# A change to a kernel

A Trainium2 kernel in raw Bass. Each change is traced through the code before it is run; then its result is given, and at the end why.

## The inputs

From the reference program:

~~~python
D_MODEL = 1024
BATCH = 1
SEQ = 256
DEPTH = 2
CHUNK = 64
MEM_LEN = 256
EPS = 1e-6
ROPE_THETA = 10000.0
MIX_WIDTH = D_MODEL // 2
A_HEAD_DIM = 64
A_HEADS = MIX_WIDTH // A_HEAD_DIM
A_KV_HEADS = A_HEADS // 4
A_WINDOW = 128
A_WIN_CHUNKS = A_WINDOW // CHUNK
B_BLOCK = 128
B_GROUPS = 4
B_GROUP_DIM = MIX_WIDTH // B_GROUPS
C_GROUPS = 8
C_CONV = 3
N_BRANCH = 3
X_HEADS = 4
X_HEAD_DIM = D_MODEL // X_HEADS
N_GROUPS = 4
EXPERTS_PER_GROUP = 8
N_EXPERTS = N_GROUPS * EXPERTS_PER_GROUP
TOP_K = 2
EXPERT_FF = D_MODEL // 2
MOE_BLOCK = 128
IN_WIDTHS = (A_HEADS * A_HEAD_DIM, A_KV_HEADS * A_HEAD_DIM, A_KV_HEADS * A_HEAD_DIM,
             MIX_WIDTH, MIX_WIDTH, MIX_WIDTH, MIX_WIDTH, MIX_WIDTH, N_BRANCH * D_MODEL)
IN_TOTAL = (A_HEADS + 2 * A_KV_HEADS) * A_HEAD_DIM + 5 * MIX_WIDTH + N_BRANCH * D_MODEL
kernel_name = 'hybrid_chunk_causal_swa_gmlp_shortconv_hmoe'
_drawn_inputs = setup_inputs
def setup_inputs(seed: int = 0) -> dict:
    key = jax.random.key(seed)
    ks = jax.random.split(key, 27)
    L, D = DEPTH, D_MODEL
    def nrm(k, shape, scale):
        return jax.random.normal(k, shape, jnp.float32) * scale
    return {
        'x': nrm(ks[0], (BATCH, SEQ, D), 1.0),
        'mem': nrm(ks[1], (BATCH, MEM_LEN, D), 1.0),
        'positions': jnp.broadcast_to(jnp.arange(SEQ, dtype=jnp.int32), (BATCH, SEQ)),
        'mix_norm': 1.0 + nrm(ks[2], (L, D), 0.05),
        'w_in': nrm(ks[3], (L, D, IN_TOTAL), D ** -0.5),
        'b_gate': nrm(ks[4], (L, N_BRANCH * D), 0.1),
        'attn_sinks': nrm(ks[5], (L, A_HEADS), 0.5),
        'gmlp_ln_g': 1.0 + nrm(ks[6], (L, MIX_WIDTH), 0.05),
        'gmlp_ln_b': nrm(ks[7], (L, MIX_WIDTH), 0.02),
        'gmlp_w_s': nrm(ks[8], (L, B_GROUPS, B_BLOCK, B_BLOCK), B_BLOCK ** -0.5),
        'gmlp_b_s': 1.0 + nrm(ks[9], (L, B_GROUPS, B_BLOCK), 0.1),
        'conv_w': nrm(ks[10], (L, C_CONV, MIX_WIDTH), C_CONV ** -0.5),
        'w_branch': nrm(ks[11], (L, N_BRANCH, MIX_WIDTH, D), MIX_WIDTH ** -0.5),
        'w_out': nrm(ks[12], (L, D, D), D ** -0.5),
        'xattn_norm': 1.0 + nrm(ks[13], (L, D), 0.05),
        'mem_norm': 1.0 + nrm(ks[14], (L, D), 0.05),
        'w_xq': nrm(ks[15], (L, D, D), D ** -0.5),
        'w_xkv': nrm(ks[16], (L, D, 2 * D), D ** -0.5),
        'w_xo': nrm(ks[17], (L, D, D), D ** -0.5),
        'ffn_norm': 1.0 + nrm(ks[18], (L, D), 0.05),
        'w_router_group': nrm(ks[19], (L, D, N_GROUPS), D ** -0.5),
        'b_router_group': nrm(ks[20], (L, N_GROUPS), 0.01),
        'w_router_expert': nrm(ks[21], (L, D, N_EXPERTS), D ** -0.5),
        'b_router_expert': nrm(ks[22], (L, N_EXPERTS), 0.01),
        'w_expert_in': nrm(ks[23], (L, N_EXPERTS, D, 2 * EXPERT_FF), D ** -0.5),
        'w_expert_out': nrm(ks[24], (L, N_EXPERTS, EXPERT_FF, D), EXPERT_FF ** -0.5),
        'final_norm': 1.0 + nrm(ks[25], (D,), 0.05),
    }
def setup_inputs(seed=0):
    import zlib
    import numpy as np
    out = dict(_drawn_inputs(seed))
    spreads = {}
    factors = {'attn_sinks': 8.0,
     'xattn_norm': 3.108,
     'mem_norm': 3.115,
     'b_router_expert': 2.929,
     'b_router_group': 3.493}
    for name, (base, spread) in spreads.items():
        noise = np.random.default_rng([zlib.crc32(name.encode()), seed]).standard_normal(out[name].shape)
        drawn = base * np.exp(spread * noise) if base else spread * noise
        out[name] = __import__('jax').numpy.asarray(drawn.astype(out[name].dtype))
    for name, factor in factors.items():
        out[name] = (out[name] * factor).astype(out[name].dtype)
    return out
~~~

## The kernel

This version passes the check below. Parts that the changes do not touch are left out, as marked.

~~~python
from contextlib import ExitStack
import numpy as np
import concourse.bass as bass
from concourse import mybir
F32 = mybir.dt.float32
F32R = mybir.dt.float32r
I32 = mybir.dt.int32
ALU = mybir.AluOpType
ACT = mybir.ActivationFunctionType
AX = mybir.AxisListType
P = 128
D = 1024
T = 256
L = 2
KC = D // P
TB = T // P
# ... lines 17 to 26 left out
UNIT = 4096
SPARE = (3, 3)
EI = 8
TURNS = NE // EI
ROW_MIX, ROW_GATE, ROW_CONV, ROW_XN, ROW_MN, ROW_FF, ROW_FIN = 0, 8, 32, 44, 52, 60, 68
ROWS = 76
C_ID, C_TRI, C_ROT, C_SWAP, C_RSW, C_INV, C_IOTA, C_IDX, C_THR, C_END = 0, 128, 256, 384, 512, 640, 641, 897, 898, 905
KV_UNITS = ["xk0", "xk1", "xv0", "xv1"]
# ... lines 35 to 37 left out
def plan_units():
    number, first_expert, pieces, at = {}, [], [], 0
    for layer in range(L):
# ... lines 41 to 57 left out
KV_JOBS = [("xk", 4), ("xv", 4)]
KV_LOAD_BEHIND = (15, 36, 54, 72)
KV_CAST_IN = (7, 13, 19, 25)
KV_PIECE_IN = (8, 9, 14, 15, 20, 21, 26, 27)
# ... lines 62 to 68 stand in the diff
        order += jobs(layer + 1, KV_JOBS) if layer + 1 < L else []
    order += jobs(L, [("norm0", 1), ("out", 4)])
    bank_of = {"xo": (0, 1, 4, 0), "htok": (5, 7, 2, 3), "router": 6, "moe": None, "place": 4, "start": 6, "table": 6}
    plan, used, at, held = {}, [0] * 8, 0, 0
    for key in order:
        early = key[0] > 0 and key[1] in ("xk", "xv")
        bank = 6 if early else bank_of.get(key[1], at % 8)
# ... lines 76 to 85 left out
        at = bank + 1
# ... lines 87 to 105 left out
def trunk(nc, A, out):
    with ExitStack() as ctx:
        def sb(name, shape, dt=F32):
# ... lines 109 to 111 left out
        def placed(name, shape, dt=F32):
            at = -(-nc.sbuf_base // 32) * 32
# ... lines 114 to 119 left out
        hT, hT_at = placed("hT", [P, KC, T])
# ... lines 121 to 123 left out
        psum = ctx.enter_context(nc.psum_tensor("banks", [P, 8, 512], F32))
        cst = sb("cst", [P, C_END])
        ones = sb("ones", [P, P])
        cosT = sb("cosT", [P, T])
        sinT = sb("sinT", [P, T])
        vec = sb("vec", [P, L, ROWS])
        sinks = sb("sinks", [P, L, 8])
        rbias = sb("rbias", [P, L, NG + NE])
        bs = sb("bs", [1, 512])
        stat = sb("stat", [P, 512])
        small = sb("small", [P, 96])
# ... lines 135 to 140 stand in the diff
        wsT = sb("wsT", [P, 4, P])
        tabi = sb("tabi", [1, 2 * 16 + 1], I32)
        zero = sb("zero", [P, P])
        mhat_dram = nc.dram_tensor("mhat", (P, KC * T), F32).ap()
        kv_dram = nc.dram_tensor("kv", (L, 2, P, KC * T), F32).ap()
        ident = cst[:, C_ID:C_ID + P]
# ... lines 147 to 172 left out
        next_mhat = over("next_mhat", whi_at, 2 * (UNIT // 2), KC, T, dt=F32)
        next_hi = over("next_hi", hT_at, 0, KC, T)
        next_lo = over("next_lo", whi_at, 2 * (UNIT // 2), KC, T)
        spare_lo = over("spare_lo", spare_at, 0, UNIT)
        m_lo = over("m_lo", arena_at, 2048, KC, T)
        m_hi = over("m_hi", arena_at, 4480, KC, T)
        k_made = region(6528, KC, T)
        v_made = region(0, TB, D)
        mem_raw = region(6528, TB, D)
        x_raw = region(8576, TB, D)
# ... lines 183 to 188 stand in the diff
        cb = region(1024, MC, T)
        merged = region(0, KC, T)
        merged_lo = over("merged_lo", arena_at, 0, KC, T)
        vtok = region(2048, 3, P)
        uT = region(2432, MC, T)
        yb_lo = over("yb_lo", arena_at, 2432, MC, T)
        vg = region(3456, TB, MW)
# ... lines 196 to 239 left out
            return r if r < R else r + SPARE[layer]
        bank_free = [sem(f"bank_free{i}") for i in range(8)]
        S = {n: sem(n) for n in (
            "acc_ready", "units_used", "act_step", "dve_step", "pool_step", "x_loaded", "mem_loaded", "cst_loaded", "small_loaded", "rows_loaded",
# ... lines 244 to 251 stand in the diff
        def moe_sems(tag):
            return {n: sem(f"{n}_{tag}") for n in (
                "sel_ready", "sel_used", "swt_turned", "swt_ready", "gathered", "xe_ready", "gu_ready", "silu_ready",
                "hid_ready", "hidT_ready", "y_done", "y_copied")}
        main_sems = moe_sems("main")
        extra_sems = [dict(moe_sems(f"extra{i}"), loaded=sem(f"extra_loaded{i}"), used=sem(f"extra_used{i}")) for i in range(L)]
# ... lines 258 to 273 left out
        def job_begin(pe, layer, name, i=0):
            bank, _, before = JOB[layer, name, i]
            if before:
                pe.wait_ge(bank_free[bank], before)
            return psum[:, bank, :]
        def job_wait(eng, layer, name, i=0):
            bank, ready, _ = JOB[layer, name, i]
            eng.wait_ge(S["acc_ready"], ready)
            return psum[:, bank, :]
        def free(layer, name, i=0):
            return bank_free[JOB[layer, name, i][0]]
        block = ctx.enter_context(nc.Block())
        @block.sync
        def _(sp):
# ... lines 288 to 303 left out
            def slot_is_free(u):
# ... lines 305 to 310 left out
                if before:
                    layer, name = before[0]
                    sp.wait_ge(S["acc_ready"], piece_job(layer, name, 0 if name == "kv" else 1)[1])
                else:
                    layer = max(i for i in range(L) if FIRST_EXPERT[i] <= u - R)
                    sp.wait_ge(S["units_used"], 3 * NE * layer + unit_at(layer, u - R - FIRST_EXPERT[layer]) + 1)
            def load_dense(layer, name):
                u = UNIT_NO[layer, name]
                src = source(layer, name)
                slot_is_free(u)
# ... lines 321 to 333 stand in the diff
                    load_dense(layer, name)
                    if name == "xq0":
                        w1 = A["w_expert_in"][layer].rearrange("e (h p k) n -> e h p (k n)", h=2, p=P)
                        if layer:
                            sp.wait_ge(S["acc_ready"], piece_job(layer, KV_UNITS[-1], 1)[1])
                        sp.dma_start(spare_units[0], w1[R // 3, R % 3]).then_inc(spare_loaded[0], 16)
                u0 = FIRST_EXPERT[layer]
                w1 = A["w_expert_in"][layer].rearrange("e (h p k) n -> e h p (k n)", h=2, p=P)
                w2 = A["w_expert_out"][layer].rearrange("e (p k) n -> e p (k n)", p=P)
                def expert_unit(place, e, x, loaded):
                    src = w1[bass.ds(e, 1), x] if x < 2 else w2[bass.ds(e, 1)]
                    sp.dma_start(place, src.squeeze(0)).then_inc(loaded, 16)
# ... lines 346 to 352 left out
                for n in range(R):
                    ring_unit(n)
                    if n == R - 1 and SPARE[layer] > 1:
                        sp.wait_ge(S["acc_ready"], piece_job(layer, "xo1", 1)[1])
                        spare_load(1)
                        sp.wait_ge(S["ssq_ready"], 4 * (layer + 1))
# ... lines 359 to 362 left out
                def next_kv_load(j):
                    name = KV_UNITS[j]
                    if j:
                        sp.wait_ge(S["acc_ready"], piece_job(layer + 1, KV_UNITS[j - 1], 1)[1])
                    else:
                        sp.wait_ge(S["mhat_stored"], 16)
                        sp.dma_start(next_mhat.rearrange("p a b -> p (a b)"), mhat_dram).then_inc(S["mhat_loaded"], 16)
                    sp.dma_start(spare_unit[:, :].rearrange("p (k n) -> p k n", k=KC), source(layer + 1, name)).then_inc(S["next_kv_loaded"], 16)
# ... lines 371 to 375 left out
                else:
                    with sp.Fori(0, TURNS - 1) as turn:
                        for n in range(head + R, head + R + 3 * EI):
                            _, slot = expert_place(layer, n)
                            sp.wait_ge(S["units_used"], turn * (3 * EI) + (3 * NE * layer + n - R + 1))
# ... lines 381 to 387 left out
                sp.sem_inc(X["used"], 1)
                sp.wait_ge(S["table_ready"], layer + 1)
                count = sp.value_load(tabi[0:1, 32:33], min_val=0, max_val=XB)
                with sp.If(count > 0):
                    with sp.Fori(0, count) as k:
                        e = sp.value_load(tabi[0:1, bass.ds(k, 1)], min_val=0, max_val=NE - 1)
                        sp.wait_ge(X["used"], k + 1)
# ... lines 395 to 398 left out
                sp.wait_ge(X["used"], count + 1)
                for x in range(3) if layer + 1 < L else []:
                    sp.sem_inc(slot_loaded[(u1 + x) % R], 16)
            for i in range(4):
                sp.wait_ge(S["out_ready"], i + 1)
                sp.dma_start(out[0].rearrange("(t p) d -> t p d", p=P)[i % 2, :, (i // 2) * 512:(i // 2) * 512 + 512],
                             arena[:, i * 512:(i + 1) * 512]).then_inc(S["stored"], 16)
            sp.wait_ge(S["stored"], 64)
        @block.gpsimd
        def _(pool):
            pool.memset(ones[:, :], 1.0).then_inc(S["pool_step"], 1)
        @block.scalar
        def _(act):
            steps = [0]
            def link(ins):
                steps[0] += 1
                ins.then_inc(S["act_step"], 1)
                act.wait_ge(S["act_step"], steps[0])
            def post(ins, stage):
                link(ins)
                act.sem_inc(S[stage], 1)
            split = [0]
            def split_to(layer, unit, half, ahead=2):
                while split[0] <= ahead_of(layer, unit, half, ahead):
                    n = split[0]
                    key = PIECES[n]
                    early = lambda piece: piece[0] > 0 and piece[1] in KV_UNITS
                    if early(key):
                        j = KV_UNITS.index(key[1])
                        act.wait_ge(S["next_kv_loaded"], 16 * (j + 1))
                        if j == 0:
                            act.wait_ge(S["units_used"], 3 * NE * (key[0] - 1) + R + 3)
                        else:
                            act.wait_ge(S["acc_ready"], piece_job(*PIECES[n - 2])[1])
                    else:
                        u = UNIT_NO[key[:2]]
                        act.wait_ge(slot_loaded[u % R], 16 * (u // R + 1))
                        if n >= HI:
                            before = PIECES[n - HI]
                            act.wait_ge(S["acc_ready"], piece_job(*((before[0], KV_UNITS[-1], 1) if early(before) else before))[1])
# ... lines 439 to 444 stand in the diff
            act.dma_start(rbias[:, :, NG:], A["b_router_expert"].unsqueeze(0).broadcast_to([P, L, NE])).then_inc(S["small_loaded"], 16)
            two = lambda acc: acc.rearrange("p (c t) -> p c t", c=2)
            def evac(layer, name, i, dst, signal, func=None, view=two):
                src = view(job_wait(act, layer, name, i))
                post(act.copy(dst, src) if func is None else act.activation(dst, src, func), signal)
                act.sem_inc(free(layer, name, i), 1)
            def root(no, layer, name):
# ... lines 452 to 458 stand in the diff
                    post(act.activation(hT[:, 2 * (j % 2):2 * (j % 2) + 2, :], two(acc), ACT.Square, accum_out=ssq[:, j:j + 1]), "ssq_ready")
                act.wait_ge(S["ssq_biased"], layer + 1)
                for tb in range(TB):
                    post(act.activation(rms_tok[:, tb:tb + 1], ssq[:, 2 + tb:3 + tb], ACT.Sqrt, bias=ssq_bias[:, tb:tb + 1],
                                        scale=1.0 / D), "rms_ready")
                n_x[0] += 1
            def x_squares():
                for i in range(4):
                    act.wait_ge(S["x_ready"], 4 * n_x[0] + i + 1)
                    post(act.activation(hT[:, 2 * i:2 * i + 2, :], xT[:, 2 * i:2 * i + 2, :], ACT.Square), "sq_ready")
                n_x[0] += 1
            def x_root(layer, name):
                root(n_norm[0], layer, name)
                n_norm[0] += 1
            def x_high():
                for i in range(4):
                    act.wait_ge(S["h_full"], 4 * (n_norm[0] - 1) + i + 1)
                    post(act.copy(h_hi[:, 2 * i:2 * i + 2, :], hT[:, 2 * i:2 * i + 2, :]), "h_high")
            def x_norm(layer, name, split_high):
                x_squares()
                x_root(layer, name)
                if split_high:
# ... lines 481 to 519 stand in the diff
            for layer in range(L):
                if layer:
                    split_to(layer, "q", 0)
                    x_norm(layer, "norm0", True)
                    act.wait_ge(S["stage_stored0"], 64)
                    act.wait_ge(S["stage_stored1"], 64)
                act.dma_start(wsr[:, :, :], A["gmlp_w_s"][layer].rearrange("g i j -> i g j")).then_inc(S["ws_loaded"], 16)
                act.dma_start(lnt[:, 0, :], A["gmlp_ln_g"][layer:layer + 1].broadcast_to([P, MW])).then_inc(S["ln_loaded"], 16)
                act.dma_start(lnt[:, 1, :], A["gmlp_ln_b"][layer:layer + 1].broadcast_to([P, MW])).then_inc(S["ln_loaded"], 16)
                act.dma_start(bs[0:1, :], A["gmlp_b_s"][layer].rearrange("g i -> (g i)").unsqueeze(0)).then_inc(S["ln_loaded"], 16)
                for l in range(L) if layer == 0 else ():
                    act.dma_start(gff[:, l, :].rearrange("p (h k) -> p h k", h=2),
                                  A["ffn_norm"][l].rearrange("(h p k) -> p h k", h=2, p=P)).then_inc(S["gff_loaded"], 16)
                act.dma_start(wr[:, :, 0:NG], A["w_router_group"][layer].rearrange("(k p) n -> p k n", p=P)).then_inc(S["wr_loaded"], 16)
                act.dma_start(wr[:, :, NG:], A["w_router_expert"][layer].rearrange("(k p) n -> p k n", p=P)).then_inc(S["wr_loaded"], 16)
# ... lines 535 to 569 left out
                for i in range(2):
                    acc = job_wait(act, layer, "pv", i)
# ... lines 572 to 580 left out
                for h in range(2):
                    for i in range(3):
                        for j in range(2):
                            split_to(layer, f"gate{i}{h}", j)
                            acc = job_wait(act, layer, f"gate{i}{h}", j)
                            if n >= 2:
                                act.wait_ge(S["sig_used"], n - 1)
                            for c in range(2):
                                col = ROW_GATE + i * KC + h * 4 + j * 2 + c
                                link(act.activation(sig[:, j, c * T:(c + 1) * T], acc[:, c * T:(c + 1) * T], ACT.Sigmoid,
                                                    bias=vec[:, layer, col:col + 1]))
                            act.sem_inc(free(layer, f"gate{i}{h}", j), 1)
                            act.sem_inc(S["sig_ready"], 1)
# ... lines 594 to 597 left out
                for i in range(4):
# ... lines 599 to 601 left out
                    act.wait_ge(S["merged_full"], 4 * layer + i + 1)
                    post(act.copy(h_hi[:, 2 * i:2 * i + 2, :], merged[:, 2 * i:2 * i + 2, :]), "merged_high")
                act.wait_ge(S["acc_ready"], JOB[layer, "br21", 1][1])
                act.wait_ge(S["merged_high"], 4 * layer + 4)
                act.wait_ge(S["merged_ready"], 4 * layer + 4)
                act.wait_ge(S[("k_stored", "stage_stored0")[layer]], (16, 64)[layer])
                act.wait_ge(S[("v_stored", "stage_stored1")[layer]], (16, 64)[layer])
                act.dma_start(kxT.rearrange("p a b -> p (a b)"), kv_dram[layer, 0]).then_inc(S["kv_loaded"], 16)
                act.dma_start(vx.rearrange("p a b -> p (a b)"), kv_dram[layer, 1]).then_inc(S["kv_loaded"], 16)
# ... lines 611 to 616 left out
                def turned(i):
                    hp, tb = i // 2, i % 2
                    acc = job_wait(act, layer, "xpt", i)
# ... lines 620 to 622 left out
                    act.sem_inc(free(layer, "xpt", i), 1)
                    act.sem_inc(S["xprobT_ready"], 1)
# ... lines 625 to 637 left out
                for i in range(4):
# ... lines 639 to 641 left out
                    acc = job_wait(act, layer, "xpv", i)
# ... lines 643 to 648 left out
                for j in range(4):
                    half, tb = j // 2, j % 2
                    acc = job_wait(act, layer, "htok", j)
                    post(act.activation(htok_hi[:, tb, half * 512:half * 512 + 512].rearrange("t (k p) -> t k p", k=4),
                                        acc.rearrange("t (p k) -> t k p", k=4), ACT.Copy, scale=rstd_tok[:, tb:tb + 1]), "htok_high")
                def router_exps():
                    act.wait_ge(S["r_shift"], layer + 1)
                    link(act.activation(rt[:, 20, 0:8], rt[:, 20, 0:8], ACT.Exp))
                    post(act.activation(rt[:, 21, 0:2], rt[:, 21, 0:2], ACT.Exp), "r_exp")
                    link(act.activation(small[:, 58:59], small[:, 95:96], ACT.Silu))
                router_exps()
                def next_kv(n):
# ... lines 661 to 667 stand in the diff
                        i = KV_PIECE_IN.index(n)
                        kind, i = i // 4, i % 4
                        stage = lnt[:, i % 2, :]
                        stored = S[f"stage_stored{i % 2}"]
                        if kind or i >= 2:
                            act.wait_ge(stored, 16 * (2 * kind + i // 2))
                        evac(layer + 1, ("xk", "xv")[kind], i, two(stage), "kv_made")
                        if kind == 0:
                            act.dma_start(kv_dram[layer + 1, 0][:, i * 512:(i + 1) * 512], stage).then_inc(stored, 16)
                        else:
                            act.dma_start(kv_dram[layer + 1, 1].rearrange("p (t d) -> p t d", t=TB)[:, :, i * 256:(i + 1) * 256],
                                          two(stage)).then_inc(stored, 16)
                act.wait_ge(S["gff_loaded"], 32)
                def experts(Q, turn, ne, after=lambda e: None):
                    n0 = turn * ne
                    for k in range(KC):
                        act.wait_ge(Q["gathered"], turn * 4 + (k // 2 + 1))
                        act.activation(xTe[:, k, 0:ne * SL], psum[:, (7, 5)[k // 2 % 2], k % 2 * T:k % 2 * T + ne * SL], ACT.Copy,
                                       scale=gff[:, layer, k:k + 1]).then_inc(Q["xe_ready"], 1)
                    for e in range(ne):
# ... lines 688 to 690 left out
                        act.copy(swt[:, e, :], psum[:, 7, 0:T]).then_inc(Q["swt_ready"], 1)
# ... lines 692 to 709 left out
        def _(dve):
            steps = [0]
            def link(ins):
                steps[0] += 1
                ins.then_inc(S["dve_step"], 1)
                dve.wait_ge(S["dve_step"], steps[0])
            def post(ins, stage):
                link(ins)
                dve.sem_inc(S[stage], 1)
            split = [0]
            def split_to(layer, unit, half, ahead=2):
                while split[0] <= ahead_of(layer, unit, half, ahead):
                    key = PIECES[split[0]]
                    dve.wait_ge(S["w_high"], split[0] + 1)
                    post(dve.tensor_tensor(piece_view(w_lo, *key), piece_view(ring, *key), high_view(*key).bitcast(F32),
                                           ALU.subtract), "w_split")
                    split[0] += 1
            def bc(v, n):
                return v.unsqueeze(2).broadcast_to([P, v.shape[1], n])
            two = lambda acc: acc.rearrange("p (c t) -> p c t", c=2)
            flat = lambda v: v.rearrange("p a b -> p (a b)")
            post(dve.memset(zero[:, :], 0.0), "zero_ready")
            post(dve.memset(small[:, 95:96], EPS), "eps_ready")
            n_norm, n_high, n_x, n_sum = [0], [0], [4], [0]
            def pair_sums(*pairs):
                for i in pairs:
# ... lines 736 to 742 stand in the diff
                link(dve.reciprocal(rstd, std))
                for i in range(5):
                    for k in (2 * i, 2 * i + 1) if i < 4 else ():
                        ins = dve.scalar_tensor_tensor(hT[:, k, :], xT[:, k, :], vec[:, layer, col + k:col + k + 1], rstd,
                                                       ALU.mult, ALU.mult)
                        if k % 2:
                            post(ins, "h_full")
                    if split_low and i:
                        n_high[0] += 1
                        dve.wait_ge(S["h_high"], n_high[0])
                        part = slice(2 * i - 2, 2 * i)
                        post(dve.tensor_tensor(h_lo[:, part, :], hT[:, part, :], h_hi[:, part, :].bitcast(F32), ALU.subtract), "h_ready")
# ... lines 755 to 778 stand in the diff
                link(dve.tensor_copy(ang, posrow[:, :]))
                link(dve.tensor_scalar(ang, ang, inv, None, ALU.mult))
                C1, C2 = 6.28125, 0.0019350051879882812
                C3 = 2 * np.pi - C1 - C2
                for dst, ahead in ((sinT[:, :], 0.0), (cosT[:, :], 0.25)):
                    link(dve.tensor_scalar(turns_f, ang, 1.0 / (2 * np.pi), ahead, ALU.mult, ALU.add))
# ... lines 785 to 796 left out
            def add_x(layer, name, i):
                acc = job_wait(dve, layer, name, i)
                dst = xT[:, 2 * i:2 * i + 2, :]
                post(dve.tensor_tensor(dst, dst, two(acc), ALU.add), "x_ready")
                dve.sem_inc(free(layer, name, i), 1)
# ... lines 802 to 808 stand in the diff
                if layer == 0:
                    dve.wait_ge(S["k_stored"], 16)
                    dve.wait_ge(S["v_stored"], 16)
                link(dve.memset(kbd[:, :, :, :], 0.0))
# ... lines 813 to 815 left out
                cos2 = cosT[:, :].unsqueeze(1).broadcast_to([P, 2, T])
# ... lines 817 to 819 left out
                for i in range(3):
                    acc = two(job_wait(dve, layer, "rot", i))
                    link(dve.tensor_tensor(tmp, acc, sin2, ALU.mult))
                    dve.sem_inc(free(layer, "rot", i), 1)
# ... lines 824 to 828 left out
                    else:
                        swapped = job_wait(dve, layer, "rot", 3)
                        link(dve.tensor_tensor(kraw[:, 0, :], kraw[:, 0, :], cosT[:, :], ALU.mult))
                        link(dve.tensor_tensor(kraw[:, 1, :], swapped[:, 0:T], cosT[:, :], ALU.mult))
                        dve.sem_inc(free(layer, "rot", 3), 1)
# ... lines 834 to 837 left out
                    dve.sem_inc(S["qk_ready"], 1)
# ... lines 839 to 842 left out
                for i in range(4):
                    g, p = i // 2, i % 2
                    acc = job_wait(dve, layer, "s", i).rearrange("p (h k) -> p h k", h=4)
# ... lines 846 to 852 left out
                    dve.sem_inc(free(layer, "s", i), 1)
                    dve.sem_inc(S["s_shifted"], 1)
# ... lines 855 to 878 left out
                job_wait(dve, layer, "pt", 3)
# ... lines 880 to 913 left out
                def merged_part(i):
                    dve.wait_ge(S["merged_high"], 4 * layer + i + 1)
                    part = slice(2 * i, 2 * i + 2)
# ... lines 917 to 940 left out
                            dve.sem_inc(S["sig_used"], 1)
                            if i == 2:
                                dve.sem_inc(S["merged_full"], 1)
# ... lines 944 to 954 left out
                def shift(i):
# ... lines 956 to 961 left out
                    dve.sem_inc(free(layer, "xs", i), 1)
                    dve.sem_inc(S["xs_shifted"], 1)
                def scale(i):
# ... lines 965 to 969 left out
                def o_part(i):
                    dve.wait_ge(S["o_high"], 4 * layer + i + 1)
                    acc = job_wait(dve, layer, "xpv", i)
                    part = slice(2 * i, 2 * i + 2)
                    post(dve.tensor_tensor(o_lo[:, part, :], two(acc), h_hi[:, part, :].bitcast(F32), ALU.subtract), "o_ready")
                    dve.sem_inc(free(layer, "xpv", i), 1)
# ... lines 976 to 997 left out
                acc = job_wait(dve, layer, "router")
# ... lines 999 to 1001 left out
                dve.sem_inc(free(layer, "router"), 1)
# ... lines 1003 to 1024 left out
                def token_low(j):
                    half, tb = j // 2, j % 2
                    part = lambda v: v[:, tb, half * 512:half * 512 + 512].rearrange("t (k p) -> t k p", k=4)
                    dve.wait_ge(S["htok_high"], 4 * layer + j + 1)
                    acc = job_wait(dve, layer, "htok", j)
                    post(dve.scalar_tensor_tensor(part(htok_lo), acc.rearrange("t (p k) -> t k p", k=4), rstd_tok[:, tb:tb + 1],
                                                  part(htok_hi).bitcast(F32), ALU.mult, ALU.subtract), "htok_ready")
                    dve.sem_inc(free(layer, "htok", j), 1)
                token_low(0)
# ... lines 1034 to 1040 stand in the diff
                pl = acc[:, 0:TB * NE].rearrange("p (t n) -> p t n", t=TB)
                dve.wait_ge(S["mask_ready"], layer + 1)
                link(dve.scalar_tensor_tensor(place[:, :, :], pl, 1.0, mask[:, :, :], ALU.add, ALU.mult))
                link(dve.tensor_scalar(place[:, :, :], place[:, :, :], -1.0, None, ALU.add))
                link(dve.tensor_scalar(tab[0:NE, 0:7], thr[0:NE], acc[0:NE, 64:65], None, ALU.is_lt))
                dve.sem_inc(free(layer, "place"), 1)
# ... lines 1047 to 1075 left out
                def main_turn(turn, before=lambda: None, between=lambda: None, after=lambda e: None):
                    def build():
                        Q = main_sems
                        io = iota[:, 0:SL].unsqueeze(1).broadcast_to([P, EI, SL])
                        at = (turn - base) * EI
# ... lines 1081 to 1092 left out
                def extra_blocks():
                    link(dve.tensor_reduce(tab[0:NE, 8:9], tab[0:NE, 0:7], AX.X, ALU.add))
                    dve.sem_inc(S["extra_ready"], 1)
                def spans():
                    acc = job_wait(dve, layer, "start")
                    link(dve.tensor_copy(tab[0:NE, 9:10], acc[0:NE, T:T + 1]))
                    dve.sem_inc(free(layer, "start"), 1)
# ... lines 1100 to 1107 left out
                    dve.sem_inc(S["span_ready"], 1)
                def table():
                    acc = job_wait(dve, layer, "table")
                    link(dve.tensor_copy(tabi[0:1, 0:33], acc[0:1, T:T + 33]))
                    dve.sem_inc(free(layer, "table"), 1)
                    dve.sem_inc(S["table_ready"], 1)
# ... lines 1114 to 1126 left out
                with dve.If(count > 0):
                    with dve.Fori(0, count) as k:
                        e = dve.value_load(tabi[0:1, bass.ds(k, 1)], min_val=0, max_val=NE - 1)
                        b = dve.value_load(tabi[0:1, bass.ds(k + 16, 1)], min_val=0, max_val=7)
                        def build():
                            Q = extra_sems[layer]
# ... lines 1133 to 1152 left out
        def _(pe):
            def done(ins):
                ins.then_inc(S["acc_ready"], 1)
            def turn_in(name, src, loaded):
                pe.wait_ge(S[loaded], 16)
                for i in range(4):
                    acc = job_begin(pe, 0, name, i)
                    for c in range(2):
                        for tb in range(TB):
                            d = (2 * i + c) * P
                            ins = pe.transpose(acc[:, c * T + tb * P:c * T + (tb + 1) * P], src[:, tb, d:d + P], ident)
                    done(ins)
            n_norm = [0]
            def norm(layer, name):
                acc = job_begin(pe, layer, name)
                for i in range(4):
                    pe.wait_ge(S["sum_ready"], 4 * n_norm[0] + i + 1)
                    ins = pe.matmul(acc[:, 0:T], ones[:, :], hT[:, 2 * i, :], start=i == 0, stop=i == 3)
                done(ins)
                n_norm[0] += 1
# ... lines 1173 to 1176 left out
            def three(acc, w, x, kc, stationary, moving, waits=None):
                for k in range(kc):
                    if waits and k % 2 == 0:
                        waits(k // 2)
# ... lines 1181 to 1185 left out
            def dense(layer, unit, job, x, kc=KC, i0=0, waits=None, halves=(0, 1)):
                for half in halves:
                    w = piece(layer, unit, half)
                    acc = job_begin(pe, layer, job, i0 + half)
                    for c in range(2):
                        ins = three(acc[:, c * T:(c + 1) * T], w, x, kc, lambda a, k: w[a][:, k, c * P:(c + 1) * P],
                                    lambda b, k: x[b][:, k, :], waits if half == 0 and c == 0 else None)
                    done(ins)
            def dense_by_parts(layer, unit, job, x, waits, i0=0):
                w, acc = {}, {}
                for part, half in ((0, 0), (1, 0), (0, 1), (1, 1), (2, 0), (2, 1), (3, 0), (3, 1)):
                    if half == 0:
                        waits(part)
# ... lines 1199 to 1209 left out
            def dense_tokens(layer, unit, job, x, i0=0, halves=(0, 1)):
                for half in halves:
                    w = piece(layer, unit, half)
                    acc = job_begin(pe, layer, job, i0 + half)
                    for tb in range(TB):
                        ins = three(acc[:, tb * T:(tb + 1) * T], w, x, KC, lambda a, k: x[a][:, k, tb * P:(tb + 1) * P],
                                    lambda b, k: w[b][:, k, :])
                    done(ins)
            h, m, o = (h_hi, h_lo), (m_hi, m_lo), (h_hi, o_lo)
            n_h = [0]
            def h_part(i):
                pe.wait_ge(S["h_ready"], 4 * n_h[0] + i + 1)
# ... lines 1222 to 1238 stand in the diff
                if layer:
                    norm(layer, "norm0")
                dense_by_parts(layer, "q", "q", h, h_part)
                n_h[0] += 1
                w = piece(layer, "kv", 0)
                acc = job_begin(pe, layer, "k")
                done(three(acc[:, 0:T], w, h, KC, lambda a, k: w[a][:, k, 0:P], lambda b, k: h[b][:, k, :]))
                acc = job_begin(pe, layer, "v")
# ... lines 1247 to 1267 left out
                for i in range(4):
                    g, p = i // 2, i % 2
                    acc = job_begin(pe, layer, "s", i).rearrange("p (h k) -> p h k", h=4)
                    for half in range(2):
                        c = 2 * p + half
                        for hp in range(2):
                            q = qT[:, 2 * g + hp, c * 64:(c + 1) * 64]
                            rows = slice(half * 64, half * 64 + 64)
# ... lines 1276 to 1570 left out
def kernel(**inputs):
# ... lines 1572 to 1580 left out
    aps["cst"] = nc.dram_tensor("in_cst", (P, C_END), F32, kind="ExternalInput").ap()
# ... lines 1582 to 1585 left out
~~~

## The check

Each version is built for the chip and then run in the instruction-level simulator with its race detector on. The run must end, and the outputs must be finite and agree with the reference within bounds. A version can fail by a data race, a semaphore race, a deadlock, NaN or inf, wrong values, a read of memory that it has not written, or a refusal by the build. The simulator fills memory that was never written with NaN and refuses most reads of bytes that still belong to an earlier tile.

## Change 1, to the kernel above

~~~diff
--- before.py
+++ after.py
@@ -62,7 +62,7 @@
 def plan_jobs():
     def jobs(layer, table):
         return [(layer, row[0], i + (row[2] if len(row) > 2 else 0)) for row in table for i in range(row[1])]
-    order = jobs(0, [("mem", 4), ("vec", 2), ("memnorm", 1), ("x", 4), ("xk", 2), ("norm0", 1), ("xk", 2, 2), ("xv", 4)])
+    order = jobs(0, [("vec", 2), ("mem", 4), ("xk", 2), ("memnorm", 1), ("x", 4), ("xk", 2, 2), ("norm0", 1), ("xv", 4)])
     for layer in range(L):
         order += jobs(layer, ([("norm0", 1)] if layer else []) + MIX_JOBS)
         order += jobs(layer, [("moe", 4), ("place", 1), ("start", 1), ("table", 1)])
@@ -135,6 +135,8 @@
         ssq, ssq_bias, rms_tok, rstd_tok = small[:, 48:52], small[:, 52:54], small[:, 54:56], small[:, 56:58]
         rstd = stat[:, 0:T]
         std = stat[:, T:2 * T]
+        mem_diag = stat[:, T:2 * T]
+        mem_ssq, mem_rms, mem_rstd_tok = small[:, 60:62], small[:, 62:64], small[:, 64:66]
         wr = sb("wr", [P, KC, NG + NE])
         gff = sb("gff", [P, L, KC])
         lnt = sb("lnt", [P, 2, MW])
@@ -183,6 +185,7 @@
         vecrows = region(4096, L, P)[0:ROWS]
         mem_T = region(0, KC, T)
         posrow = lnt[:, 0, 0:T].bitcast(I32)
+        mem_rstd = lnt[:, 1, T:2 * T]
         qT = region(0, MC, T)
         kbd = region(1024, 2, 2, T)
         cx = region(0, MC, T)
@@ -244,8 +247,8 @@
             "ws_loaded", "ln_loaded", "wr_loaded", "x_ready", "mem_ready", "sq_ready", "sum_ready", "std_ready", "h_full", "h_high", "h_ready",
             "vec_ready", "angles", "rope_ready", "qraw_ready", "qk_ready", "v_ready", "gelu_ready", "ln_std", "ln_var", "vn_ready",
             "ws_ready", "ws_masked", "s_shifted", "s_exped", "prob_ready", "probT_ready", "c_ready", "y_full", "y_high", "y_ready",
-            "sig_ready", "sig_used", "merged_full", "merged_high", "merged_ready", "kv_made", "k_stored", "v_stored", "kv_loaded",
-            "mhat_ready", "mhat_stored", "mhat_loaded", "m_high", "m_ready", "next_kv_loaded", "stage_stored0", "stage_stored1",
+            "sig_ready", "sig_used", "merged_full", "merged_high", "merged_ready", "kv_made", "k_made", "k_stored", "v_stored", "kv_loaded",
+            "mem_squared", "mem_rooted", "mem_diag_ready", "mem_rstd_ready", "mhat_ready", "mhat_stored", "mhat_loaded", "m_high", "m_ready", "next_kv_loaded", "stage_stored0", "stage_stored1",
             "qx_ready", "xs_shifted", "xs_exped", "xprob_ready", "xprobT_ready", "o_high", "o_ready", "htok_high", "htok_ready", "gff_loaded", "wr_scaled", "ssq_ready", "ssq_biased", "rms_ready", "rstd_ready", "r_shift",
             "r_exp", "mask_ready", "extra_ready", "span_ready", "table_ready", "out_ready", "stored", "zero_ready", "eps_ready",
             "w_high", "w_split")}
@@ -321,13 +324,9 @@
                 _, kc, n = src.shape
                 sp.dma_start(ring[:, u % R, 0:kc * n].rearrange("p (k n) -> p k n", k=kc), src).then_inc(slot_loaded[u % R], 16)
             sp.dma_start(mem_raw, A["mem"][0].rearrange("(t p) d -> p t d", p=P)).then_inc(S["mem_loaded"], 16)
+            load_dense(0, KV_UNITS[0])
             sp.dma_start(x_raw, A["x"][0].rearrange("(t p) d -> p t d", p=P)).then_inc(S["x_loaded"], 16)
-            for src, at in ((A["mix_norm"], ROW_MIX), (A["b_gate"], ROW_GATE), (A["conv_w"].rearrange("l k n -> l (k n)"), ROW_CONV),
-                            (A["xattn_norm"], ROW_XN), (A["mem_norm"], ROW_MN), (A["ffn_norm"], ROW_FF),
-                            (A["final_norm"].unsqueeze(0).broadcast_to([L, D]), ROW_FIN)):
-                rows = src.rearrange("l (r p) -> r l p", p=P)
-                sp.dma_start(vecrows[at:at + rows.shape[0], :, :], rows).then_inc(S["rows_loaded"], 16)
-            for name in KV_UNITS:
+            for name in KV_UNITS[1:]:
                 load_dense(0, name)
             for layer in range(L):
                 for name in MIX_UNITS[3:] if layer else MIX_UNITS:
@@ -439,6 +438,11 @@
                     post(act.copy(high_view(*key), piece_view(ring, *key)), "w_high")
                     split[0] += 1
             act.dma_start(cst[:, :], A["cst"]).then_inc(S["cst_loaded"], 16)
+            for src, at in ((A["mix_norm"], ROW_MIX), (A["b_gate"], ROW_GATE), (A["conv_w"].rearrange("l k n -> l (k n)"), ROW_CONV),
+                            (A["xattn_norm"], ROW_XN), (A["mem_norm"], ROW_MN), (A["ffn_norm"], ROW_FF),
+                            (A["final_norm"].unsqueeze(0).broadcast_to([L, D]), ROW_FIN)):
+                rows = src.rearrange("l (r p) -> r l p", p=P)
+                act.dma_start(vecrows[at:at + rows.shape[0], :, :], rows).then_inc(S["rows_loaded"], 16)
             act.dma_start(posrow[:, :], A["positions"].broadcast_to([P, T])).then_inc(S["small_loaded"], 16)
             act.dma_start(sinks[:, :, :], A["attn_sinks"].unsqueeze(0).broadcast_to([P, L, 8])).then_inc(S["small_loaded"], 16)
             act.dma_start(rbias[:, :, 0:NG], A["b_router_group"].unsqueeze(0).broadcast_to([P, L, NG])).then_inc(S["small_loaded"], 16)
@@ -452,7 +456,7 @@
                 acc = job_wait(act, layer, name)
                 post(act.activation(std, acc[:, 0:T], ACT.Sqrt, bias=small[:, 95:96], scale=1.0 / D), "std_ready")
                 act.sem_inc(free(layer, name), 1)
-            n_norm, n_x = [1], [0]
+            n_norm, n_x = [0], [0]
             def token_roots(layer):
                 for j in range(4):
                     acc = job_wait(act, layer, "htok", j)
@@ -481,39 +485,53 @@
                     x_high()
             def memory_high(layer, memory, high):
                 for k in range(KC):
-                    if layer == 0:
-                        act.wait_ge(S["mhat_ready"], k // 2 + 1)
-                    post(act.activation(high[:, k, :], memory[:, k, :], ACT.Copy,
+                    post(act.activation(high[:, k, :], memory(k), ACT.Copy,
                                         scale=vec[:, layer, ROW_MN + k:ROW_MN + k + 1]), "m_high")
-            def make_k(layer, between=lambda: None):
-                for i in range(4):
-                    split_to(layer, f"xk{i // 2}", i % 2)
-                    evac(layer, "xk", i, k_made[:, 2 * i:2 * i + 2, :], "kv_made")
-                    if i == 1:
-                        between()
-                act.dma_start(kv_dram[layer, 0], k_made.rearrange("p a b -> p (a b)")).then_inc(S["k_stored"], 16)
-            def make_v(layer):
-                for i in range(4):
-                    split_to(layer, f"xv{i // 2}", i % 2)
-                    evac(layer, "xv", i, v_made[:, :, i * 256:i * 256 + 256], "kv_made")
-                act.dma_start(kv_dram[layer, 1], v_made.rearrange("p a b -> p (a b)")).then_inc(S["v_stored"], 16)
+            def v_part(i):
+                acc = two(job_wait(act, 0, "xv", i))
+                for tb in range(TB):
+                    post(act.activation(v_made[:, tb, i * 256:i * 256 + 256], acc[:, tb, :], ACT.Copy,
+                                        scale=mem_rstd_tok[:, tb:tb + 1]), "kv_made")
+                act.sem_inc(free(0, "xv", i), 1)
             act.wait_ge(S["eps_ready"], 1)
+            link(act.activation(small[:, 58:59], small[:, 95:96], ACT.Sqrt))
+            act.wait_ge(S["vec_ready"], 1)
+            memory_high(0, lambda k: two(job_wait(act, 0, "mem", k // 2))[:, k % 2, :], m_hi)
+            split_to(0, "xk0", 0, ahead=0)
+            split_to(0, "xk0", 1, ahead=0)
+            for tb in range(TB):
+                post(act.activation(hT[:, 0:4, :].rearrange("p a b -> p (a b)"), mem_raw[:, tb, :], ACT.Square,
+                                    accum_out=mem_ssq[:, tb:tb + 1]), "mem_squared")
+            post(act.activation(mem_rms, mem_ssq, ACT.Sqrt, bias=small[:, 95:96], scale=1.0 / D), "mem_rooted")
             for i in range(4):
+                act.wait_ge(S["m_ready"], 2 * i + 2)
                 evac(0, "mem", i, mem_T[:, 2 * i:2 * i + 2, :], "mem_ready")
-                post(act.activation(hT[:, 2 * i:2 * i + 2, :], mem_T[:, 2 * i:2 * i + 2, :], ACT.Square), "sq_ready")
-            root(0, 0, "memnorm")
+            split_to(0, "xk1", 0, ahead=0)
+            acc = job_wait(act, 0, "memnorm")
+            post(act.copy(mem_rstd, acc[:, 0:T]), "mem_rstd_ready")
+            act.sem_inc(free(0, "memnorm"), 1)
+            split_to(0, "xk1", 1, ahead=0)
             for i in range(4):
                 evac(0, "x", i, xT[:, 2 * i:2 * i + 2, :], "x_ready")
-            split_to(0, "xk0", 0, ahead=0)
-            act.wait_ge(S["vec_ready"], 1)
-            memory_high(0, mem_T, m_hi)
+            x_squares()
+            split_to(0, "xv0", 0, ahead=0)
+            act.wait_ge(S["mhat_ready"], 4)
             act.dma_start(mhat_dram, mem_T.rearrange("p a b -> p (a b)")).then_inc(S["mhat_stored"], 16)
-            split_to(0, "xk0", 0)
-            x_squares()
-            make_k(0, lambda: x_root(0, "norm0"))
+            split_to(0, "xv0", 1, ahead=0)
+            x_root(0, "norm0")
+            split_to(0, "xv1", 0, ahead=0)
             x_high()
+            act.wait_ge(S["k_made"], 4)
+            act.dma_start(kv_dram[0, 0], k_made.rearrange("p a b -> p (a b)")).then_inc(S["k_stored"], 16)
             act.wait_ge(S["mhat_stored"], 16)
-            make_v(0)
+            v_part(0)
+            split_to(0, "xv1", 1, ahead=0)
+            v_part(1)
+            split_to(0, "q", 0, ahead=0)
+            v_part(2)
+            split_to(0, "q", 1, ahead=0)
+            v_part(3)
+            act.dma_start(kv_dram[0, 1], v_made.rearrange("p a b -> p (a b)")).then_inc(S["v_stored"], 16)
             for n, table in enumerate((sinT, cosT)):
                 act.wait_ge(S["angles"], n + 1)
                 post(act.activation(table[:, :], table[:, :], ACT.Sin), "rope_ready")
@@ -661,7 +679,7 @@
                     if n == KV_CAST_IN[0] - 1:
                         act.wait_ge(S["mhat_loaded"], 16)
                         act.wait_ge(S["units_used"], 3 * NE * layer + R + 3)
-                        memory_high(layer + 1, next_mhat, next_hi)
+                        memory_high(layer + 1, lambda k: next_mhat[:, k, :], next_hi)
                     if n in KV_CAST_IN:
                         split_to(layer + 1, KV_UNITS[KV_CAST_IN.index(n)], 1, ahead=0)
                     if n in KV_PIECE_IN:
@@ -736,7 +754,6 @@
                     n_sum[0] += 1
                     dve.wait_ge(S["sq_ready"], n_sum[0])
                     post(dve.tensor_tensor(hT[:, 2 * i, :], hT[:, 2 * i, :], hT[:, 2 * i + 1, :], ALU.add), "sum_ready")
-            pair_sums(0, 1, 2, 3)
             def norm(col, layer, split_low):
                 dve.wait_ge(S["std_ready"], n_norm[0] + 1)
                 n_norm[0] += 1
@@ -755,24 +772,38 @@
             def memory_low(layer, memory, high, low):
                 for k in range(KC):
                     dve.wait_ge(S["m_high"], KC * layer + k + 1)
-                    post(dve.scalar_tensor_tensor(low[:, k, :], memory[:, k, :], vec[:, layer, ROW_MN + k:ROW_MN + k + 1],
+                    post(dve.scalar_tensor_tensor(low[:, k, :], memory(k), vec[:, layer, ROW_MN + k:ROW_MN + k + 1],
                                                   high[:, k, :].bitcast(F32), ALU.mult, ALU.subtract), "m_ready")
             for i in range(2):
                 acc = job_wait(dve, 0, "vec", i)
                 post(dve.tensor_copy(vec[:, i, :], acc[:, 0:ROWS]), "vec_ready")
                 dve.sem_inc(free(0, "vec", i), 1)
-            dve.wait_ge(S["std_ready"], 1)
-            n_norm[0] = 1
-            link(dve.reciprocal(rstd, std))
+            def k_part(i):
+                acc = two(job_wait(dve, 0, "xk", i))
+                post(dve.tensor_tensor(k_made[:, 2 * i:2 * i + 2, :], acc, mem_rstd.unsqueeze(1).broadcast_to([P, 2, T]),
+                                       ALU.mult), "k_made")
+                dve.sem_inc(free(0, "xk", i), 1)
+            memory_low(0, lambda k: two(job_wait(dve, 0, "mem", k // 2))[:, k % 2, :], m_hi, m_lo)
+            split_to(0, "xk0", 1, ahead=0)
+            dve.wait_ge(S["mem_rooted"], 1)
+            link(dve.reciprocal(mem_rstd_tok, mem_rms))
+            for tb in range(TB):
+                post(dve.tensor_scalar(mem_diag[:, tb * P:(tb + 1) * P], ident, mem_rstd_tok[:, tb:tb + 1], None, ALU.mult),
+                     "mem_diag_ready")
+            split_to(0, "xk1", 0, ahead=0)
+            dve.wait_ge(S["mem_rstd_ready"], 1)
+            k_part(0)
+            k_part(1)
+            split_to(0, "xk1", 1, ahead=0)
+            pair_sums(0, 1, 2, 3)
+            split_to(0, "xv0", 0, ahead=0)
             for i in range(4):
+                dve.wait_ge(S["mem_ready"], i + 1)
                 part = mem_T[:, 2 * i:2 * i + 2, :]
-                post(dve.tensor_tensor(part, part, rstd.unsqueeze(1).broadcast_to([P, 2, T]), ALU.mult), "mhat_ready")
-                dve.sem_inc(S["h_full"], 1)
-            memory_low(0, mem_T, m_hi, m_lo)
-            split_to(0, "xk0", 1, ahead=0)
-            dve.wait_ge(S["x_ready"], 4)
-            pair_sums(0, 1, 2, 3)
-            split_to(0, "xk1", 1, ahead=0)
+                post(dve.tensor_tensor(part, part, mem_rstd.unsqueeze(1).broadcast_to([P, 2, T]), ALU.mult), "mhat_ready")
+            k_part(2)
+            split_to(0, "xv0", 1, ahead=0)
+            k_part(3)
             def angles():
                 dve.wait_ge(S["small_loaded"], 64)
                 ang, turns_f = lnt[:, 0, T:2 * T], lnt[:, 1, 0:T]
@@ -802,7 +833,7 @@
             for layer in range(L):
                 norm(ROW_MIX, layer, True)
                 if layer == 0:
-                    split_to(0, "xv0", 1, ahead=0)
+                    split_to(0, "xv1", 1, ahead=0)
                     angles()
                 split_to(layer, "q", 0)
                 split_to(layer, "q", 1)
@@ -1034,7 +1065,7 @@
                 token_low(1)
                 def next_kv(n):
                     if n == KV_CAST_IN[0] - 1:
-                        memory_low(layer + 1, next_mhat, next_hi, next_lo)
+                        memory_low(layer + 1, lambda k: next_mhat[:, k, :], next_hi, next_lo)
                     if n in KV_CAST_IN:
                         split_to(layer + 1, KV_UNITS[KV_CAST_IN.index(n)], 1, ahead=0)
                 acc = job_wait(dve, layer, "place")
@@ -1222,17 +1253,21 @@
             def m_part(layer):
                 return lambda i: pe.wait_ge(S["m_ready"], KC * layer + 2 * i + 2)
             pe.wait_ge(S["cst_loaded"], 16)
-            turn_in("mem", mem_raw, "mem_loaded")
             pe.wait_ge(S["rows_loaded"], 16 * 7)
             for layer in range(L):
                 acc = job_begin(pe, 0, "vec", layer)
                 done(pe.transpose(acc[:, 0:ROWS], vecrows[:, layer, :], ident[0:ROWS, 0:ROWS]))
+            turn_in("mem", mem_raw, "mem_loaded")
+            dense(0, "xk0", "xk", m, waits=m_part(0))
             pe.wait_ge(S["pool_step"], 1)
-            norm(0, "memnorm")
+            acc = job_begin(pe, 0, "memnorm")
+            for tb in range(TB):
+                pe.wait_ge(S["mem_diag_ready"], tb + 1)
+                ins = pe.matmul(acc[:, tb * P:(tb + 1) * P], ones[:, :], mem_diag[:, tb * P:(tb + 1) * P], start=True, stop=True)
+            done(ins)
             turn_in("x", x_raw, "x_loaded")
-            dense(0, "xk0", "xk", m, waits=m_part(0))
+            dense(0, "xk1", "xk", m, i0=2)
             norm(0, "norm0")
-            dense(0, "xk1", "xk", m, i0=2)
             for i in range(2):
                 dense_tokens(0, f"xv{i}", "xv", m, i0=2 * i)
             for layer in range(L):
~~~

### Trace

1. Hunks in order.
- `plan_jobs`: the opening becomes vec, mem, xk(0,1), memnorm, x, xk(2,3), norm0, xv.
- Aliases: `mem_diag` on `stat[:, T:2*T]`, which is also `std`; `mem_ssq`, `mem_rms`, `mem_rstd_tok` on `small[:, 60:66]`; `mem_rstd` on `lnt[:, 1, T:2*T]`.
- Five new semaphores.
- SP: `xk0` loads before x; the row loads move to ACT.
- ACT: `n_norm` starts at 0; `memory_high` takes a function; a new opening with `v_part`; `next_kv` is adapted.
- DVE: the first `pair_sums` goes; `memory_low` reads PSUM; `k_part`, the diagonal and the mhat scaling are new; `xv1` replaces `xv0` in a split.
- PE: new order, and memnorm becomes ones times a diagonal.

2. Does PE order match the plan? PE runs vec×2, mem×4, `dense(0, "xk0"...)`, memnorm, x×4, xk1, norm0, xv×4, which is the plan's order, so `acc_ready` values agree. If `at % 8` governs from 0, the banks are vec 0,1; mem 2–5; xk 6,7; memnorm 0; x 1–4; xk(2,3) 5,6; norm0 7; xv 0–3.

3. Do the counters still agree after memnorm leaves the norm path? `sq_ready` now starts with x: ACT posts 1..4 and `pair_sums(0, 1, 2, 3)` waits for 1..4. PE `norm` waits `4 * n_norm[0] + i + 1`, which is 1..4. DVE `norm` waits `std_ready` 1, which norm0's root posts first. `x_high` waits `h_full` 1..4; the memory's four `h_full` increments and the old `n_norm` of 1 went together. In the opening `kv_made` totals 8 before (4+4) and 8 now (4 parts × 2). These all balance.

4. Removed waits: `x_ready` 4 on DVE is implied by `sq_ready`, since `x_squares` waits for `x_ready`. The old `std_ready` wait belonged to the removed root. DVE's later `vec` reads follow its own linked copies.

5. Arena overlaps. `k_made` at 6528..8576 is `mem_raw`. ACT's squares of `mem_raw` precede `mem_rooted` and `mem_rstd_ready`, for which DVE waits before `k_part(0)`; PE's transposes precede the xk job. `v_made` at 0..2048 is `mem_T`; `act.wait_ge(S["mhat_stored"], 16)` stands before `v_part(0)`. `vecrows` spans 4096..4352, below `m_hi` at 4480. No byte clash there.

6. Is `mem_diag` overwritten early by `std`? ACT writes `std` only after job norm0, which PE issues after the memnorm matmuls that read it; MATMULs complete in program order. `mem_rstd` lies in `lnt[:, 1, 256:512]`, while `angles` uses `lnt[:, 1, 0:T]` and `lnt[:, 0, T:2*T]`. The later gamma/beta DMAs come after ACT's wait for `k_made` 4, so `k_part(3)` is over.

7. Arithmetic. Token tb*128+p has its sum in column tb, partition p; ones.T @ diag gives rstd[t] on every partition. K is scaled by column, V per token partition, and mhat is mem times rstd without the weight. That is the same normalisation, moved past the linear map. Two `start=True` matmuls share the bank on disjoint columns and neither accumulates, so clearing bits does no harm.

8. Deadlock? ACT's evacuation of mem i waits for `m_ready` 2i+2, which DVE posts needing only `m_high`. DVE's diagonal needs `mem_rooted`, posted by ACT before those evacuations. PE's memnorm needs xk0, whose splits both engines reach. DVE's `split_to(0, "xk1", 0)` needs a cast that ACT makes after evacuating mem. x reuses banks 2–4, freed by those copies. xk(3) reuses bank 6, freed by `k_part(0)`; norm0 reuses bank 7, freed by `k_part(1)`. `split_to(0, "xv1", 0)` stands before `x_high`, and its HI wait concerns at latest an xv0 job, which needs no h. ACT then waits for `k_made` 4, which DVE reaches before `norm`. HI is left out; values 2 and 3 both run through.

9. New operands. `memory_low` has one PSUM tensor (`memory(k)`), with `vec` and `high` in SBUF; `k_part` has one PSUM input too. The Trainium skill's PSUM page allows one PSUM tensor input for VectorE. `ident` is loaded before PE's vec jobs, on which DVE waited. All of `small[:, 60:66]` is written before it is read.

10. PSUM access by two engines. Before, ACT alone read the mem banks. Now ACT runs `memory_high` with `two(job_wait(act, 0, "mem", k // 2))[:, k % 2, :]` and DVE runs `memory_low` on the same view. For k=0, ACT reads mem job 0, columns 0..255, and posts `m_high` 1. DVE's `dve.wait_ge(S["m_high"], KC * layer + k + 1)` passes and it reads those columns.

11. What does ACT do meanwhile? It proceeds at once to k=1: job 0 again, columns 256..511 of the same bank, all 128 partitions. Nothing between ACT's k=0 and k=1 waits for `m_ready`. The only `m_ready` wait, `act.wait_ge(S["m_ready"], 2 * i + 2)`, comes after all eight casts and the squares. So ACT's k=1 read and DVE's k=0 read are unordered in one bank.

12. Middle and last trips: k=4 and k=5 both use job 2, so DVE's read of 4 may meet ACT's read of 5. For k=6 and 7 it is job 3. The overlap repeats for all four banks, and both instructions become ready on the same event.

13. Is read against read harmless? The data bytes do not conflict, but the Trainium skill's PSUM page says ScalarE and VectorE reads in one bank × quadrant collide even at disjoint columns, raise an error, and mostly return wrong data to the readers. Printed older pairs avoid it: for `htok`, ACT casts a whole job in one instruction, DVE follows, and the next job is in another bank (5,7,2,3). Here each bank is split into two ACT instructions.

14. Later pairs: the evacuation of mem i waits until DVE has read both its halves, so at worst DVE is in another bank. `next_kv` passes an SBUF view and has no such conflict.

15. Weighing: counts, aliases, banks, arithmetic and progress hold. The one fault found is unordered ACT and DVE access to the mem banks, met in the opening on k=0/k=1. Its operations are both reads, so a detector that looks only at bytes would pass it; by the stated bank rule it is a conflict. The forecast is a PSUM bank conflict, with real doubt.

Verdict before the run: it fails with a data race (chance of passing: 47 in 100).

### Result

The version failed with a data race.

~~~text
PsumBankConflict: PSUM bank conflict (core 0): DVE READ(banks) and the earlier Activation READ(banks) both use PSUM bank 2, partitions 0-31, and nothing orders them: the earlier instruction is Activation instruction #15 and engine DVE is only synchronized with Activation instructions through #14.
Prior Instruction I-833 : ACT Activation wait:S[acc_ready]>=3 out=[dt.float32r@m_hi_60_set+256:[[2048, 128], [1, 256]]] in=[dt.float32@banks_set+1280:[[4096, 128], [1, 256]], 0, dt.float32@vec_set+53:[[152, 128], [1, 1]], 0] func=ActivationFunctionType.Copy  update:S[act_step]++1
Current Instruction I-3035 : DVE TensorScalarPtr wait:S[acc_ready]>=3 out=[dt.float32r@m_lo_59_set:[[2048, 128], [1, 256]]] in=[dt.float32@banks_set+1024:[[4096, 128], [1, 256]], dt.float32@vec_set+52:[[152, 128], [1, 1]], dt.float32@m_hi_60_set:[[2048, 128], [1, 256]]] op0=AluOpType.mult reverse0=False op1=AluOpType.subtract reverse1=False apply_transpose=False is_tensor_scalar_addr=False is_scalar_tensor_tensor=True is_tensor_tensor_scan=False negate_second_output=False  update:S[dve_step]++1
~~~

## Trying a fix

Steps 10 and 11 found this. I-833 is ACT's k=1 cast, instruction #15, at offset 1280; I-3035 is DVE's k=0 subtraction at 1024, ordered only through #14. Both use bank 2. DVE must wait for both casts of a job.

~~~diff
--- before.py
+++ after.py
@@ -772,5 +772,5 @@
             def memory_low(layer, memory, high, low):
                 for k in range(KC):
-                    dve.wait_ge(S["m_high"], KC * layer + k + 1)
+                    dve.wait_ge(S["m_high"], KC * layer + k // 2 * 2 + 2)
                     post(dve.scalar_tensor_tensor(low[:, k, :], memory(k), vec[:, layer, ROW_MN + k:ROW_MN + k + 1],
                                                   high[:, k, :].bitcast(F32), ALU.mult, ALU.subtract), "m_ready")
~~~

DVE now waits for 2, 2, 4, 4, 6, 6, 8, 8, so ACT has left each bank first. ACT's eight casts wait for no m_ready, and evacuation i needs only 2i+2, so no cycle arises. In layer 1 the counts are 10 to 16, all posted by one memory_high call. The remaining risk is a second fault in the reordered opening, where left-out split and region lines matter. Chance of passing: 77 in 100.

The patched version passed the check.

The pass confirms that the mem-bank reads are now ordered and that the check finds no second fault behind them; the patched version was not run on a chip. The patch cures the fault. It gives up DVE's subtraction for an even channel overlapping ACT's cast of the next one, needed in layer 0 only: in layer 1 `next_mhat` lies in SBUF, so the later even-channel waits there are more order than the bank rule asks.

## Why change 1 failed

The deciding rule is the one on the Trainium skill's PSUM page, which the message enforces: two engines' accesses to one bank × quadrant must be ordered, even when both are reads and their columns are disjoint. Before the change both engines read `mem_T` in SBUF, where that rule does not apply.

On a chip. The fault is real where the two reads overlap in time: the page reports ScalarE-read with VectorE-read raising `PSUM_COLLISION`, with colliding reads mostly wrong.

The trace in hindsight. The forecast was right. Steps 10 and 11 decided it, and step 13 supplied the rule that read against read counts. The result settles the doubt in step 15 over a detector that looks only at bytes: this one tracks banks. Bank 2 for mem job 0 agrees with step 2, which rested on the printed `at % 8` default and, in part, on bank-allocation lines that are left out. Step 8 left the HI wait partly to left-out lines; the patched version, which keeps that order, ran to its end. Step 1 is wrong in one detail that does not bear on the result: it lists the mhat scaling as new, but the kernel before already scaled `mem_T`, by `rstd`, and posted `mhat_ready`; the change moves that scaling and takes `mem_rstd` for it.

To carry over. When a change lets two engines access the same PSUM bank × quadrant, check every pair of their accesses there, reads and disjoint columns included. Each instruction of the first engine must either be covered by the semaphore value that the second engine waits for, as both casts of a job now are, or itself wait for the second engine's access, as ACT's evacuation of mem i does with `m_ready`.
